# A change to a kernel

A Trainium2 kernel in Tile for eight cores. Each change is traced through the code before it is run; then its result is given, and at the end why.

## The inputs

From the reference program:

~~~python
D_MODEL = 1024
BATCH = 1
SEQ = 2048
DEPTH = 1
CTX_LEN = 256
GRID_W = 64
MIX_W = 2 * D_MODEL
SSD_W = MIX_W // 2
HY_W = MIX_W - SSD_W
SSD_HEADDIM = 64
SSD_HEADS = SSD_W // SSD_HEADDIM
SSD_GROUPS = 2
SSD_STATE = 128
SSD_CONV = 3
CHUNK = 128
HY_CONV = 3
HY_EMB = 33
HY_BANDS = (HY_EMB - 1) // 2
HY_FILT_W = 64
HY_TARGET = 1e-2
HY_FAST_PCT = 0.3
HY_SLOW_PCT = 1.5
HY_MIN_DECAY = math.log(HY_TARGET) / HY_SLOW_PCT
HY_MAX_DECAY = math.log(HY_TARGET) / HY_FAST_PCT
EPS = 1e-6
XBC_W = SSD_W + 2 * SSD_GROUPS * SSD_STATE
COL_ZS = 0
COL_XBC = COL_ZS + SSD_W
COL_DT = COL_XBC + XBC_W
COL_ZH = COL_DT + 2 * SSD_HEADS
COL_HY = COL_ZH + HY_W
IN_W = COL_HY + 3 * HY_W
kernel_name = 'hymba_ssd_hyena_prefix_dit'
~~~

The reference program's inputs, by name, type and shape, before any split over the cores:

~~~text
x: bfloat16 [1, 2048, 1024]
c: bfloat16 [1, 1024]
ctx: bfloat16 [1, 256, 1024]
c_ctx: bfloat16 [1024]
norm_w: bfloat16 [1, 1024]
ada_w: bfloat16 [1, 1024, 3072]
ada_b: bfloat16 [1, 3072]
w_in: bfloat16 [1, 1024, 6688]
ssd_conv_w: bfloat16 [1, 3, 1536]
ssd_conv_b: bfloat16 [1, 1536]
dt_bias: bfloat16 [1, 2, 16]
a_log: bfloat16 [1, 2, 16]
d_skip: bfloat16 [1, 2, 16]
hy_conv_w: bfloat16 [1, 3, 3072]
hy_conv_b: bfloat16 [1, 3072]
filt_w1: bfloat16 [1, 33, 64]
filt_b1: bfloat16 [1, 64]
filt_w2: bfloat16 [1, 64, 64]
filt_b2: bfloat16 [1, 64]
filt_w3: bfloat16 [1, 64, 64]
filt_b3: bfloat16 [1, 64]
filt_w4: bfloat16 [1, 64, 2048]
filt_freq: bfloat16 [1, 64]
hy_bias: bfloat16 [1, 1024]
gnorm_w: bfloat16 [1, 2048]
w_out: bfloat16 [1, 2048, 1024]
final_norm_w: bfloat16 [1024]
~~~

## The kernel

This version passes the check below. Parts that the changes do not touch are left out, as marked.

~~~python
import math
import numpy as np
import concourse.bass as bass
from concourse import mybir
import concourse.tile as tile
from concourse.libnrt import CoreAddress, logical_to_physical_core_id, get_dma_mask_from_physical
BF = mybir.dt.bfloat16
F32 = mybir.dt.float32
AF = mybir.ActivationFunctionType
OP = mybir.AluOpType
ALL = [list(range(8))]
EPS = 1e-6
W8 = ("core_a", "core_b", "hbm")
C_ZS, C_XBC, C_DT, C_ZH, C_HY = 0, 1024, 2560, 2592, 3616
def input_shard_spec():
    return {
        "x": (None, W8, None),
        "ctx": (None, W8, None),
        "ada_w": (None, None, W8),
        "ada_b": (None, W8),
        "dt_bias": (None, None, W8),
        "a_log": (None, None, W8),
        "d_skip": (None, None, W8),
        "hy_bias": (None, W8),
    }
def fft_consts():
# ... lines 27 to 32 left out
    for b in range(32):
        q[:, b, 0] = np.cos(2 * np.pi * n1 * b / 64)
        q[:, b, 1] = -np.sin(2 * np.pi * n1 * b / 64) if b else np.cos(np.pi * n1)
    for m in range(4):
        F1[m, :, :, :, m] = q
# ... lines 38 to 49 left out
    R = np.zeros((128, 64))
    I = np.zeros((128, 64))
# ... lines 52 to 58 left out
    sp[:, 1, 0], sp[:, 1, 64] = 0, 0
    w = np.full(32, 2.0)
    w[0] = 1.0
    Mi[0:32, 0, 0:64] = w[:, None] * np.cos(th0).T
    Mi[64:96, 0, 0:64] = -w[:, None] * np.sin(th0).T
    Mi[64, 0, 0:64] = np.cos(np.pi * n2)
    Mi[32:64, 0, 64:128] = 2 * np.cos(th3).T
    Mi[96:128, 0, 64:128] = -2 * np.sin(th3).T
    G1 = np.zeros((2, 32, 32))
    for b in range(32):
        G1[0, b] = (2 if b else 1) * np.cos(2 * np.pi * n1 * b / 64) / 4096
        G1[1, b] = (-2 * np.sin(2 * np.pi * n1 * b / 64) if b else np.cos(np.pi * n1)) / 4096
    G = np.zeros((2, 64, 2, 32))
    for m in range(2):
        G[m, :, m, :] = G1.reshape(64, 32)
    return (F1.reshape(128, 256), Mu.reshape(128, -1), Mi.reshape(128, -1),
            sp.reshape(128, -1), G.reshape(128, 64))
def perm_positions():
    j, m, n1 = np.meshgrid(np.arange(16), np.arange(4), np.arange(32), indexing="ij")
    return (64 * n1 + 4 * j + m).reshape(-1)
def kernel(tc, ins, outs):
    nc = tc.nc
    out = outs[0]
    V, A, P, T = nc.vector, nc.scalar, nc.gpsimd, nc.tensor
    pid = nc.partition_id()
    bf = np.dtype("float32")
    import ml_dtypes
    bfn = ml_dtypes.bfloat16
    F1, Mu, Mi, sp, G = fft_consts()
    L = 2048
    pos = perm_positions()
# ... lines 90 to 92 left out
    ph = (f * wv).astype(np.float64)
    feats = np.concatenate([t[:, None], np.cos(ph), -np.sin(ph)], axis=1).astype(np.float32)
    feats_p = np.ascontiguousarray(feats[pos].T)
    negt = np.ascontiguousarray(-t[pos].reshape(16, 128).T)
    deltas = np.abs(np.linspace(math.log(1e-2) / 1.5, math.log(1e-2) / 0.3, 1024, dtype=np.float32))
    k = np.arange(128)
# ... lines 99 to 101 left out
    lt = (k[:, None] < k[None, :]).astype(np.float32)
    masks = np.concatenate([le, ge, gt, lt, np.eye(128, dtype=np.float32)], axis=1)
    sgn = np.ones((128, 1), np.float32)
    sgn[:64] = -1.0
    d_F1 = nc.inline_tensor(F1.astype(bfn), name="cF1")
    Mu3 = Mu.reshape(128, 32, 128)
    Mu3 = np.concatenate([Mu3, -Mu3[:, :, 0:64]], axis=2).reshape(128, -1)
    d_Mu = nc.inline_tensor(Mu3.astype(bfn), name="cMu")
    d_Mi = nc.inline_tensor(Mi.astype(bfn), name="cMi")
    d_sp = nc.inline_tensor(sp.astype(bfn), name="csp")
    d_G = nc.inline_tensor(G.astype(bfn), name="cG")
    d_feat = nc.inline_tensor(feats_p, name="cfeat")
    d_negt = nc.inline_tensor(np.concatenate([negt, sgn], axis=1), name="cnegt")
    d_delta = nc.inline_tensor(deltas.reshape(1, 1024), name="cdelta")
    d_mask = nc.inline_tensor(masks.astype(bfn), name="cmask")
    from contextlib import ExitStack
    with ExitStack() as es:
        cp = es.enter_context(tc.sbuf_pool(name="cp", bufs=1))
        xp = es.enter_context(tc.sbuf_pool(name="xp", bufs=1))
        wk = es.enter_context(tc.sbuf_pool(name="wk", bufs=2))
        pp = es.enter_context(tc.psum_pool(name="pp", bufs=1))
        share = dict(win="A", x0="A", yo1="A", sdf="BC", zz="hpv", stt="BC", of0="hpv", of1="BC", yg1="xdt", x1="D", ys="D", o1_0="D",
                     yh="E", o1_1="E", cl="E", cvb="H", y2_1="A", xn="F", u="F", yg0="F", h3g="G", xcg="G", XTu="G", y2_0="G", xs="I", yo0="I",
                     w_bc="xdt", bc_in="hpv", w_dta="xsc", dl="BCc", cnn="junk", xdc="junk", cn="BC", ada_w="hpv", gb="src0", fnw="src1", craw="feat", gath0="H", gath1="cM")
        def sb(shape, dt, name):
            return cp.tile(shape, dt, name=name, tag=share.get(name, name))
        def wt(shape, dt, tag, bufs=2):
            return wk.tile(shape, dt, name=tag, tag=tag, bufs=bufs)
        def ps(tag, shape=(128, 512), dt=F32, bufs=None):
            if tag == "yT":
                return pp.tile(list(shape), dt, name="yT", tag="yT", bufs=2)
            return pp.tile(list(shape), dt, name=tag, tag="ps", bufs=6)
        SY, AC, PO = nc.sync, nc.scalar, nc.gpsimd
        class gated:
            def __init__(self, on):
                self.on = on
            def __enter__(self):
                state["gate"] = self.on
            def __exit__(self, *a):
                state["gate"] = None
        state = {"gate": None}
        sync_dma = SY.dma_start
        def ld(**kw):
            i = sync_dma(**kw)
            if state["gate"] is not None:
                a, b = (getattr(q, "ins", q) for q in (i, state["gate"]))
                tc.add_manual_dep(a, b.name, mybir.DependencyInfo(mybir.DependencyClass.Sync, mybir.DependencyReason.SCHED_ONLY), reason="gate")
            return i
        ada_w = sb([128, 8, 384], BF, "ada_w")
        xl = sb([128, 2, 1024], BF, "xl")
        cl = sb([32, 1024], BF, "cl")
        cvec = sb([128, 2, 8], BF, "cvec")
        adab = sb([128, 3], BF, "adab")
# ... lines 155 to 165 left out
        SY.dma_start(out=ada_w[:], in_=ins["ada_w"][0].rearrange("(k p) c -> p k c", p=128))
        PO.dma_start(out=cl[:], in_=ins["ctx"][0])
        AC.dma_start(out=adab[:], in_=ins["ada_b"][0].rearrange("(i p) -> p i", p=128))
        SY.dma_start(out=xl[:], in_=ins["x"][0].rearrange("(t p) d -> p t d", p=128))
# ... lines 170 to 198 left out
        def ldw(name, col, eng):
            w = cp.tile([128, 8, 128], BF, name=name, tag="w", bufs=4)
            ld(out=w[:], in_=w_in[:, :, bass.ds(pid * 128 + col, 128)])
            return w
        w_dt = sb([128, 8, 2, 2], BF, "w_dt")
        w_dta = sb([128, 8, 32], BF, "w_dta")
        def f32(src, shape, name):
            o = sb(shape, F32, name)
            V.tensor_copy(o[:], src[:])
            return o
        neghalf = sb([128, 2], F32, "neghalf")
        V.memset(neghalf[:], -0.5)
        def rsqrt_mean(dst, ssum, n, np_=128):
            w = ssum.shape[-1]
            V.tensor_scalar(dst, ssum, 1.0 / n, EPS, OP.mult, OP.add)
            P.tensor_tensor(dst, dst, neghalf[0:np_, 0:w], OP.pow)
        svec = sb([128, 8, 2], BF, "svec")
# ... lines 216 to 222 left out
        rc = sb([32, 1], F32, "rc")
        xn = sb([128, 2, 1024], BF, "xn")
        src0 = sb([128, 8, 160], BF, "src0")
        src1 = sb([128, 8, 128], BF, "src1")
        xg0 = xp.tile([128, 8, 8, 160], BF, name="xg0", offset=0)
        xg1 = xp.tile([128, 8, 8, 128], BF, name="xg1", offset=20480)
        sc1 = sb([64, 1], F32, "sc1")
        sc2 = sb([64, 3], F32, "sc2")
        MAGIC = 1.5 * 2.0 ** 23
        h3 = sb([64, 256], BF, "h3")
        h3g = sb([64, 8, 256], BF, "h3g")
        win = sb([128, 16, 128], BF, "win")
        ENG = mybir.EngineType
        with tc.manual_schedule(engines={ENG.DVE, ENG.Activation}):
            A.activation(svec[:].rearrange("p k i -> p i k"), cvec[:], AF.Silu)
            adps = ps("mm")
            for i in range(3):
                for kk in range(8):
                    T.matmul(adps[:, 2 * i:2 * i + 2], ada_w[:, kk, 128 * i:128 * i + 128], svec[:, kk, :], start=kk == 0, stop=kk == 7)
            ad_i = V.tensor_tensor(ad[:], adps[:, 0:6].rearrange("p (i j) -> p i j", i=3), adab[:].unsqueeze(2).broadcast_to([128, 3, 2]), OP.add)
            with tc.collective(replica_groups=ALL, shared_outs=[adg[:]], sems=1) as cc:
                inc = cc.remote_dma_broadcast_einops(adg[:], ad[:].rearrange("p i j -> p (i j)"), remote_sem=cc.sems[0], repeat="R p f -> S p R f")
                cc.wait_inc(cc.sems[0], inc, acquire=[adg[:]])
            adv = adg[:].rearrange("p r (i j) -> p (r i) j", i=3)
            with gated(ad_i):
                ld(out=w_bc[:], in_=w_in[:, :, C_XBC + 1024:C_XBC + 1536])
                for i in range(4):
# ... lines 250 to 257 left out
                ld(out=w_dta[:], in_=w_in[:, :, C_DT:C_DT + 32])
            A.activation(junk[0:32, :], cl[:], AF.Square, accum_out=ssc[:])
            A.activation(junk[:], xl[:, 0, :], AF.Square, accum_out=ss[:, 0:1])
            junk2 = sb([128, 1024], BF, "cn")
            V.scalar_tensor_tensor(junk2[:], xl[:, 1, :], 1.0, xl[:, 1, :], OP.mult, OP.mult, accum_out=ss[:, 1:2])
            rsqrt_mean(rc[:], ssc[:], 1024, 32)
            rsqrt_mean(rx[:], ss[:], 1024)
            fw1f = f32(fw1, [33, 64], "fw1f")
            fbf = f32(fb, [64, 4], "fbf")
# ... lines 267 to 270 left out
            def layer(l):
                zp = ps("mm", (64, 256))
                T.matmul(zp[:], fw1f[:] if l == 0 else fw23f[:, l - 1, :], state["cur"][:], start=True, stop=True)
                yv = wt([64, 256], F32, "t1")
                rv = wt([64, 256], F32, "t2")
                V.tensor_scalar(yv[:], zp[:], sc1[:], sc2[:, l:l + 1], OP.mult, OP.add)
                V.tensor_scalar(rv[:], yv[:], MAGIC, MAGIC, OP.add, OP.subtract)
                V.tensor_tensor(yv[:], yv[:], rv[:], OP.subtract)
                hn = h3 if l == 2 else wt([64, 256], F32, "E")
                A.activation(hn[:], yv[:], AF.Sin, scale=6.283185)
                state["cur"] = hn
# ... lines 282 to 296 left out
            def modulate(dst, src, kk, eng):
                if eng is V:
                    return V.tensor_scalar(dst, src, asc[:, kk, 0:1], adv[:, kk, 0:1], OP.mult, OP.add)
                return A.activation(dst, src, AF.Identity, scale=asc[:, kk, 0:1], bias=adv[:, kk, 0:1])
# ... lines 301 to 313 left out
        with tc.collective(replica_groups=ALL, shared_outs=[xg0[:], xg1[:], h3g[:]], sems=3) as cc:
            inc = cc.remote_dma_broadcast_einops(xg0[:].rearrange("p r k t -> p r (k t)"), src0[:].rearrange("p k t -> p (k t)"), remote_sem=cc.sems[0], repeat="R p f -> S p R f")
            inc1 = cc.remote_dma_broadcast_einops(xg1[:].rearrange("p r k t -> p r (k t)"), src1[:].rearrange("p k t -> p (k t)"), remote_sem=cc.sems[1], repeat="R p f -> S p R f")
            inc2 = cc.remote_dma_broadcast_einops(h3g[:], h3[:], remote_sem=cc.sems[2], repeat="R p f -> S p R f")
            cc.wait_inc(cc.sems[0], inc, acquire=[xg0[:]])
            cc.wait_inc(cc.sems[1], inc1, acquire=[xg1[:]])
            cc.wait_inc(cc.sems[2], inc2, acquire=[h3g[:]])
        with gated(last_src):
            ld(out=skp[:], in_=ins["hy_bias"][0:1, :])
# ... lines 323 to 336 left out
        xcg = sb([128, 8, 256], BF, "xcg")
        ones = sb([128, 128], BF, "ones")
# ... lines 339 to 341 left out
        with tc.issue_after(last_src.ins):
# ... lines 343 to 349 left out
            for q in range(4):
                for t3 in range(3):
                    V.tensor_scalar(dgc[:, q, t3, :], ident, scwf[:, t3:t3 + 1] if q == 0 else hcwf[:, q - 1, t3:t3 + 1], None, OP.mult)
        def flat(ap):
            return ap.rearrange("p a b -> p (a b)")
        hold = {}
        def g_bc():
            cvs = []
            cvb = sb([128, 4, 4, 64], F32, "cvb")
            def fin(i):
                A.activation(bc_in[:, 4 * (i % 2), 256 * (i // 2):256 * (i // 2) + 256], flat(cvs[i]), AF.Silu)
            for i in range(4):
                g, isc = i % 2, i // 2
                o = ps("mm", (128, 288))
# ... lines 364 to 379 left out
            od = ps("mm", (128, 2, 32))
# ... lines 381 to 393 left out
            with tc.collective(replica_groups=ALL, shared_outs=[bc32[:]], sems=1, stream="b") as cc:
                inc = cc.remote_dma_broadcast_einops(bc32[:], bc_in32[:], remote_sem=cc.sems[0], rearrange="R p S f -> S p R f")
                cc.wait_inc(cc.sems[0], inc, acquire=[bc32[:]])
            yield
        def Bc(ch):
            return bc[:, ch // 2, 128 * (ch % 2):128 * (ch % 2) + 128]
        def Cc(ch):
            return bc[:, ch // 2, 256 + 128 * (ch % 2):384 + 128 * (ch % 2)]
        HH = sb([128, 2, 32, 128], BF, "H")
# ... lines 403 to 407 left out
                o = ps("mm", (128, 2, 256))
# ... lines 409 to 425 left out
        def g_filt():
            sdf = sb([128, 2, 16, 128], BF, "sdf")
            sf, df = sdf[:, 0], sdf[:, 1]
            for j2 in range(8):
                hp = ps("mm", (128, 2, 2, 128))
                for jj in range(2):
                    T.matmul(flat(hp[:, jj]), h3v[:, 2 * j2 + jj, :], flat(fw4sd[:]), start=True, stop=True)
                V.tensor_tensor(sdf[:, :, 2 * j2:2 * j2 + 2, :].rearrange("p u j c -> p j u c"), hp[:],
                                win[:, 2 * j2:2 * j2 + 2, :].unsqueeze(2).broadcast_to([128, 2, 2, 128]), OP.mult)
                if j2 == 0:
                    h0 = ps("mm", (1, 128))
                    T.matmul(h0[:], h3v[:, 0, 0:1], fw4[:, 0, :], start=True, stop=True)
                    V.tensor_tensor(sf[0:1, 0, :], h0[:], skp[:], OP.add)
                    V.tensor_copy(df[0:1, 0, :], h0[:])
                if j2 % 2:
                    yield
            for XT, H, which in ((sf, Hr, 0), (df, Hi, 1)):
                res = []
                yield from g_fwd(XT, res)
                A2 = res[0]
                for b4 in range(8):
                    o = ps("mm", (128, 4, 128))
                    for bb in range(4):
                        b = 4 * b4 + bb
                        if b == 0:
                            T.matmul(o[:, bb, :], csp[:, which, :], A2[:, b, :], start=True, stop=True)
                            continue
                        T.matmul(o[0:64, bb, :], cMu[:, b, 64 * which:64 * which + 64], A2[:, b, :], start=True, stop=True)
                    if b4 == 0:
                        A.activation(H[:, 0, :], o[:, 0, :], AF.Copy, scale=1.0 - 2 * which)
                    lo = 0 if b4 else 1
                    if b4 % 2 == 0:
                        V.tensor_scalar(H[0:64, 4 * b4 + lo:4 * b4 + 4, :], o[0:64, lo:4], 1.0 - 2 * which, None, OP.mult)
                    else:
                        A.activation(H[0:64, 4 * b4:4 * b4 + 4, :], o[0:64], AF.Copy, scale=1.0 - 2 * which)
                    if b4 % 4 == 3:
                        lo = 1 if b4 == 3 else 16
                        SY.dma_start(out=H[64:128, lo:4 * b4 + 4, :], in_=H[0:64, lo:4 * b4 + 4, :])
                    if b4 % 2:
                        yield
        def proj(w, c, rh):
            o = ps("mm", (128, 512))
            for kk in range(8):
                if c == 0:
                    rhs = xg0[:, 4 * rh:4 * rh + 4, kk, 32:160]
                else:
                    rhs = xg1[:, 4 * rh:4 * rh + 4, kk, :]
                T.matmul(o[:], w[:, kk, :], rhs, start=kk == 0, stop=kk == 7)
            return o
        def tview(tl, c, rh):
            return tl[:, 1024 * c + 512 * rh:1024 * c + 512 * rh + 512]
        def g_conv(w, q, fin):
            pend = None
            def conv(c, rh, yb):
                o2 = ps("mm", (128, 8, 64))
                T.matmul(o2[:], dgc[:, q, 1, :], yb[:], start=True, stop=False, skip_group_check=True)
                T.matmul(o2[:, :, 1:64], dgc[:, q, 0, :], yb[:, :, 0:63], start=False, stop=False, skip_group_check=True)
                T.matmul(o2[:, :, 0:63], dgc[:, q, 2, :], yb[:, :, 1:64], start=False, stop=True, skip_group_check=True)
                fin(c, rh, flat(o2[:]))
# ... lines 485 to 495 left out
        def g_gate(w, dst):
            for c in range(2):
                for rh in range(2):
                    o = proj(w, c, rh)
                    A.activation(tview(dst, c, rh), o[:], AF.Silu)
                    yield
        def tok(tl, ch):
            off = 1024 * (ch % 2) + 128 * (ch // 2)
            return tl[:, off:off + 128]
        xs = sb([128, 2048], BF, "xs")
# ... lines 506 to 517 left out
        gwf = sb([128, 2], F32, "gwf")
        dsum = sb([128, 1], F32, "dsum")
        def g_dt():
            P.tensor_copy(xcg[:].rearrange("p k (r t) -> p k r t", r=8), xg0[:, :, :, 0:32].rearrange("p r k t -> p k r t"))
            with tc.issue_after(hold["last_bc"].ins):
                V.tensor_copy(gwf[:], gw[:])
                V.tensor_tensor(dsum[:], dsk[:, 0:1], dsk[:, 1:2], OP.add)
            yield from g_conv(w_xs, 0, lambda c, rh, o: A.activation(tview(xs, c, rh), o, AF.Silu, bias=scbf[:]))
            dtp = ps("mm", (128, 2, 4))
            for m in range(2):
                for kk in range(8):
                    T.matmul(dtp[:, m, :], xcg[:, kk, 128 * m:128 * m + 128], w_dt[:, kk].rearrange("p d h -> p (d h)"), start=kk == 0, stop=kk == 7)
            bias = dtb[:].rearrange("p d h -> p (d h)")
            V.tensor_tensor(dt[:, 16:18], dtp[:], bias.unsqueeze(1).broadcast_to([128, 2, 4]), OP.add)
            V.tensor_tensor(dt[:, 0:16].rearrange("p (r t) e -> p r t e", t=2), bc32[:, :, 292:300].rearrange("p r (t e) -> p r t e", t=2),
                            bias.unsqueeze(1).unsqueeze(1).broadcast_to([128, 8, 2, 4]), OP.add)
            V.tensor_scalar(dn[:], dt[:], -1.0, None, OP.mult)
            V.tensor_tensor(dn[:], dt[:], dn[:], OP.min)
            o = ps("mm", (128, 256))
            for kk in range(8):
                T.matmul(o[:], w_xs[:, kk, :], xcg[:, kk, :], start=kk == 0, stop=kk == 7)
            V.tensor_copy(craw[:].rearrange("p i (r t) -> p i r t", r=8), bc[:, :, 512:576].rearrange("p r (i t) -> p i r t", i=2))
            V.tensor_copy(cpar[:].rearrange("p i t -> p (i t)"), bc[:, 0, 576:584])
            cvs = []
            for src, w0, w1, w2, b in ((o[:], scwf[:, 0:1], scwf[:, 1:2], scwf[:, 2:3], scbf[:]),
                                       *((craw[:, i, :], cpar[:, i, 0:1], cpar[:, i, 1:2], cpar[:, i, 2:3], cpar[:, i, 3:4]) for i in range(2))):
                cv = wt([128, 256], F32, "cvx", bufs=3)
                A.activation(cv[:], src, AF.Identity, bias=b, scale=w1)
                V.scalar_tensor_tensor(cv[:, 1:256], src[:, 0:255], w0, cv[:, 1:256], OP.mult, OP.add)
                V.scalar_tensor_tensor(cv[:, 0:255], src[:, 1:256], w2, cv[:, 0:255], OP.mult, OP.add)
                cvs.append(cv)
            yield
            for cv, dst in zip(cvs, (xsc[:], BCc[:, 0, :], BCc[:, 1, :])):
                A.activation(dst, cv[:], AF.Silu)
            A.activation(dn[:], dn[:], AF.Exp)
            A.activation(aneg[:], alg[:].rearrange("p d h -> p (d h)"), AF.Exp)
            A.activation(dn[:], dn[:], AF.Ln, bias=1.0)
            V.scalar_tensor_tensor(dt[:], dt[:], 0.0, dn[:], OP.max, OP.add)
            V.scalar_tensor_tensor(abf[:], dt[:], -1.0, aneg[:].unsqueeze(1).broadcast_to([128, 18, 4]), OP.mult, OP.mult)
            yield
            cum = ps("mm", (128, 5, 72))
            ab2 = abf[:].rearrange("p c e -> p (c e)")
            for i, m in enumerate([mk[:, 2, :], mk[:, 3, :], mk[:, 0, :], mk[:, 1, :], ones[:]]):
                T.matmul(cum[:, i, :], m, ab2, start=True, stop=True)
            cmv = cum[:].rearrange("p i (c d h) -> p i c d h", d=2, h=2)
            tev = te[:].rearrange("p c (d h) -> p c d h", d=2)
            for d in range(2):
                A.activation(tev[:, :, d, :], cmv[:, d, :, d, :], AF.Exp)
                A.activation(eev[:, :, d, :], cmv[:, 2 + d, :, d, :], AF.Exp)
            A.activation(dec[:].rearrange("p c e -> p (c e)"), cum[:, 4, :], AF.Exp)
            yield
        def g_states():
            xdt = hold["xdt"] = sb([128, 16, 2, 128], BF, "xdt")
            stt = hold["stt"] = sb([128, 18, 256], BF, "stt")
            xdc = sb([128, 2, 2, 128], BF, "xdc")
            pend = None
            def fin(c0, n, bt, xe):
                for q2 in range(0, n, 2):
                    so = ps("ss", (128, 2, 256))
                    for q in range(2):
                        T.matmul(so[:, q, :], bt[:, q2 + q, :], xe[:, q2 + q, :], start=True, stop=True)
                    A.activation(stt[:, c0 + q2:c0 + q2 + 2, :], so[:], AF.Copy)
            for grp in ([16, 17], [0, 1, 2, 3], [12, 13, 14, 15], [4, 5, 6, 7], [8, 9, 10, 11]):
                n, c0 = len(grp), grp[0]
                xt = ps("tp", (128, 4, 2, 128), BF)
                for q, ch in enumerate(grp):
                    if ch < 16:
                        xc, bcc = tok(xs, ch), Bc(ch)
                    else:
                        xc, bcc = xsc[:, 128 * (ch - 16):128 * (ch - 15)], BCc[:, 0, 128 * (ch - 16):128 * (ch - 15)]
                    T.transpose(xt[:, q, 0, :], xc, ident)
                    T.transpose(xt[:, q, 1, :], bcc, ident)
                bt = wt([128, 4, 128], BF, "bt", bufs=2)
                V.tensor_copy(bt[:, 0:n], xt[:, 0:n, 1, :])
                xd = xdc[:] if c0 == 16 else xdt[:, c0:c0 + n]
                for d in range(2):
                    V.tensor_tensor(xd[:, :, d, :].rearrange("p c (h q) -> p c h q", h=2),
                                    xt[:, 0:n, 0, :].rearrange("p c (h q) -> p c h q", h=2),
                                    dt[:, c0:c0 + n, 2 * d:2 * d + 2].unsqueeze(3).broadcast_to([128, n, 2, 64]), OP.mult)
                xe = wt([128, 4, 256], BF, "am", bufs=2)
                P.tensor_tensor(xe[:, 0:n].rearrange("p c (e q) -> p (c e) q", e=4), xd.rearrange("p c d (h q) -> p (c d h) q", h=2),
                                te[:, c0:c0 + n].rearrange("p c e -> p (c e)").unsqueeze(2).broadcast_to([128, 4 * n, 64]), OP.mult)
                yield
                if pend:
                    fin(*pend)
                pend = (c0, n, bt, xe)
            yield
            fin(*pend)
            hold["hpv"] = stt
            orders = [[16, 17] + list(range(16)), [17, 16] + list(range(15, -1, -1))]
            prevs = [stt[:, orders[d][0], 128 * d:128 * d + 128] for d in range(2)]
            for n in range(1, 18):
                for d in range(2):
                    ch, prev = orders[d][n], prevs[d]
                    if n < 17:
                        nxt = wt([128, 128], F32, f"st{d}", bufs=3)
                        for h in range(2):
                            hs, dc = slice(64 * h, 64 * h + 64), dec[:, ch, 2 * d + h:2 * d + h + 1]
                            V.scalar_tensor_tensor(nxt[:, hs], prev[:, hs], dc, stt[:, ch, 128 * d + 64 * h:128 * d + 64 * h + 64], OP.mult, OP.add)
                    if ch < 16:
                        P.tensor_copy(stt[:, ch, 128 * d:128 * d + 128], prev)
                    prevs[d] = nxt[:]
            yield
        gb = []
        def g_gb():
            gb.append(sb([128, 1024], BF, "gb"))
            for hf in range(2):
                o = ps("mm")
                for kk in range(4):
                    dg = wt([128, 128], BF, "dg")
                    with tc.issue_after(hold["last_bc"].ins):
                        V.tensor_scalar(dg[:], ident, adv[:, 16 + 4 * hf + kk, 0:1], None, OP.mult)
                    T.matmul(o[:, 128 * kk:128 * kk + 128], ones[:], dg[:], start=True, stop=True)
                A.activation(gb[0][:, 512 * hf:512 * hf + 512], o[:], AF.Copy)
                yield
        x1 = sb([128, 2048], BF, "x1")
        u = sb([128, 2048], BF, "u")
        uw = u[:].rearrange("p (q r c a) -> p c a r q", r=8, c=2, a=2)
        def fin_v(c, rh, o):
            o2 = o.rearrange("p (r a q) -> p a r q", r=4, a=2)
            for a in range(2):
                V.scalar_tensor_tensor(uw[:, c, a, 4 * rh:4 * rh + 4], o2[:, a], hcbf[:, 2:3],
                                       tview(x1, c, rh).rearrange("p (r a q) -> p a r q", r=4, a=2)[:, a], OP.add, OP.mult)
        def g_x1v():
            yield from g_conv(w_x1, 2, lambda c, rh, o: A.activation(tview(x1, c, rh), o, AF.Identity, bias=hcbf[:, 1:2]))
            yield from g_conv(w_v, 3, fin_v)
        def g_spec():
            XTu = sb([128, 16, 128], BF, "XTu")
            uv = u[:].rearrange("p (j q) -> p j q", j=16)
            for j8 in range(2):
                o = ps("tp", (128, 8, 128), BF)
                for j in range(8):
                    T.transpose(o[:, j, :], uv[:, 8 * j8 + j], ident)
                V.tensor_copy(XTu[:, 8 * j8:8 * j8 + 8, :], o[:])
                yield
            res = []
            yield from g_fwd(XTu, res)
            A2 = res[0]
            Y = hold["Y"] = wt([128, 32, 128], BF, "big8", bufs=2)
            for b4 in range(8):
                o1 = ps("mm", (128, 4, 128))
                o2 = ps("mm", (128, 4, 128))
                for bb in range(4):
                    b = 4 * b4 + bb
                    T.matmul(o1[:, bb, :], cMu[:, b, 0:128], A2[:, b, :], start=True, stop=True)
                for bb in range(4):
                    b = 4 * b4 + bb
                    T.matmul(o2[:, bb, :], cMu[:, b, 64:192], A2[:, b, :], start=True, stop=True)
                t1 = wt([128, 4, 128], BF, "t1")
                t2 = wt([128, 4, 128], BF, "t2")
                V.tensor_tensor(t1[:], o1[:], Hr[:, 4 * b4:4 * b4 + 4, :], OP.mult)
                V.tensor_tensor(t2[:], o2[:], Hi[:, 4 * b4:4 * b4 + 4, :], OP.mult)
                P.tensor_tensor(Y[:, 4 * b4:4 * b4 + 4, :], t1[:], t2[:], OP.add)
                yield
        yg32 = [None, None]
        yo32 = [None, None]
        rrs = [None, None]
        def exchange(i):
            yo32[i] = sb([128, 8, 130], F32, f"yo{i}")
            with tc.collective(replica_groups=ALL, shared_outs=[yo32[i][:]], sems=1, stream=f"y{i}") as cc:
                inc = cc.remote_dma_broadcast_einops(yo32[i][:], yg32[i][:], remote_sem=cc.sems[0], rearrange="R p S f -> S p R f")
                cc.wait_inc(cc.sems[0], inc, acquire=[yo32[i][:]])
            sst = wt([128, 2], F32, "sst")
            V.tensor_reduce(sst[:], yo32[i][:, :, 128:130].rearrange("p r e -> p e r"), axis=mybir.AxisListType.X, op=OP.add)
            rrs[i] = wt([128, 2], F32, "rr")
            rsqrt_mean(rrs[i][:], sst[:], 1024)
        def g_ssd(zs):
            xdt, hpv = hold["xdt"], hold["hpv"]
            ys = sb([128, 2048], BF, "ys")
            yg32[0] = sb([128, 8, 130], F32, "yg0")
            yg = yg32[0][:].bitcast(BF)
            y2 = sb([128, 2048], BF, "y2_0")
            pend = []
            yTs = {}
            def close(c4):
                sl = slice(512 * c4, 512 * c4 + 512)
                V.scalar_tensor_tensor(ys[:, sl], xs[:, sl], dsum[:], yTs[c4][:], OP.mult, OP.add)
                V.tensor_tensor(ys[:, sl], ys[:, sl], zs[:, sl], OP.mult)
                c, r4 = c4 // 2, 4 * (c4 % 2)
                V.tensor_scalar(yg[:, r4:r4 + 4, 128 * c:128 * c + 128], ys[:, sl].rearrange("p (r t) -> p r t", r=4), gwf[:, 0:1], None, OP.mult)
                A.activation(y2[:, sl], ys[:, sl], AF.Square)
            def sums(c4):
                c, r4 = c4 // 2, 4 * (c4 % 2)
                so = ps("mm", (128, 4))
                for q in range(4):
                    T.matmul(so[:, q:q + 1], y2[:, 512 * c4 + 128 * q:512 * c4 + 128 * q + 128], ones[:, 0:1], start=True, stop=True)
                V.tensor_copy(yg32[0][:, r4:r4 + 4, 128 + c], so[:])
            def fin(c4, cq, ch, M, ti):
                if cq == 0:
                    yTs[c4] = ps("yT", (128, 512))
                yc = yTs[c4][:, 128 * cq:128 * cq + 128]
                for h in range(2):
                    for d in range(2):
                        T.matmul(yc[64 * h:64 * h + 64, :], xdt[:, ch, d, 64 * h:64 * h + 64], M[:, d, h, :], start=d == 0, stop=False, skip_group_check=True)
                for d in range(2):
                    T.matmul(yc, ti[:, d].rearrange("p h q -> p (h q)"), ident, start=False, stop=d == 1, skip_group_check=True)
                if cq == 3:
                    close(c4)
            for c4 in range(4):
                for cq in range(4):
                    ch = 8 * (c4 % 2) + 2 * cq + c4 // 2
                    if cq % 2 == 0:
                        am = wt([128, 2, 2, 2, 128], BF, "am", bufs=2)
                        c0 = 8 * (c4 % 2) + 2 * cq + c4 // 2
                        for d in range(2):
# ... lines 723 to 725 left out
                    for d in range(2):
                        T.matmul(flat(sg[:, d]), mk[:, 2 + d, :], flat(am[:, cq % 2, d]), start=True, stop=True)
                    gi = ps("tp", (128, 512))
                    T.matmul(gi[:, 0:128], Bc(ch), Cc(ch), start=True, stop=True)
                    T.matmul(gi[:, 128:384], Cc(ch), hpv[:, ch, :], start=True, stop=True)
                    E = wt([128, 2, 2, 128], BF, "E")
                    A.activation(E[:], sg[:], AF.Exp)
                    gm = wt([128, 2, 128], BF, "gm")
                    V.tensor_tensor(gm[:], gi[:, 0:128].unsqueeze(1).broadcast_to([128, 2, 128]), mk[:, 0:2, :], OP.mult)
                    ti = wt([128, 2, 2, 64], BF, "ti", bufs=3)
                    V.tensor_tensor(ti[:], gi[:, 128:384].rearrange("p (d h q) -> p d h q", d=2, h=2),
                                    eev[:, ch].unsqueeze(3).broadcast_to([128, 2, 2, 64]), OP.mult)
                    M = wt([128, 2, 2, 128], BF, "M", bufs=3)
# ... lines 739 to 750 left out
            sums(3)
            exchange(0)
            yield
        def g_x0(zh):
            x0 = hold["x0"] = sb([128, 2048], BF, "x0")
            yield from g_conv(w_x0, 1, lambda c, rh, o: V.scalar_tensor_tensor(tview(x0, c, rh), o, hcbf[:, 0:1], tview(zh, c, rh), OP.add, OP.mult))
        def g_inv():
            Y, x0 = hold["Y"], hold["x0"]
            Bs = wt([128, 64, 2, 32], BF, "big8", bufs=2)
            for b4 in range(8):
                o = ps("mm", (128, 4, 2, 64))
                for bb in range(4):
                    T.matmul(o[:, bb].rearrange("p r n -> p (r n)"), Y[:, 4 * b4 + bb, :], cMi[:, 4 * b4 + bb, :], start=True, stop=True)
                dst = Bs[:, :, :, 4 * b4:4 * b4 + 4].rearrange("p n r b -> p r n b")
                src = o[:].rearrange("p b r n -> p r n b")
                for rr_ in range(2):
                    if b4 % 2:
                        A.activation(dst[:, rr_], src[:, rr_], AF.Copy)
                    else:
                        V.tensor_copy(dst[:, rr_], src[:, rr_])
                yield
            Bt = wt([128, 32, 128], BF, "big8", bufs=2)
            for b8 in range(4):
                o = ps("tp", (128, 8, 128), BF)
                for b in range(8):
                    m = 8 * b8 + b
                    T.transpose(o[:, b, :], Bs[:, 2 * m:2 * m + 2].rearrange("p n r b -> p (n r b)"), ident)
                V.tensor_copy(Bt[:, 8 * b8:8 * b8 + 8, :], o[:])
                yield
            yh = sb([128, 2048], BF, "yh")
            y2 = sb([128, 2048], BF, "y2_1")
            yg32[1] = sb([128, 8, 130], F32, "yg1")
            yg = yg32[1][:].bitcast(BF)
            for m8 in range(4):
                o = ps("mm", (128, 16, 32))
                for m in range(8):
                    T.matmul(flat(o[:, 2 * m:2 * m + 2, :]), Bt[:, 8 * m8 + m, :], cG[:], start=True, stop=True)
                for c in range(2):
                    dv = yh[:, 1024 * c:1024 * c + 1024].rearrange("p (r a n) -> p r a n", r=8, a=2)[:, :, :, 16 * m8:16 * m8 + 16]
                    xv = x0[:, 1024 * c:1024 * c + 1024].rearrange("p (r a n) -> p r a n", r=8, a=2)[:, :, :, 16 * m8:16 * m8 + 16]
                    ov = o[:].rearrange("p n (r c a) -> p c r a n", r=8, c=2)[:, c]
                    V.tensor_tensor(dv, ov, xv, OP.mult)
                if m8 < 3:
                    yield
            for c in range(2):
                sl = slice(1024 * c, 1024 * c + 1024)
                V.tensor_scalar(yg[:, :, 128 * c:128 * c + 128], yh[:, sl].rearrange("p (r t) -> p r t", r=8), gwf[:, 1:2], None, OP.mult)
                A.activation(y2[:, sl], yh[:, sl], AF.Square)
            yield
            so = ps("mm", (128, 2, 8))
            for b in range(16):
                T.matmul(so[:, b // 8, b % 8:b % 8 + 1], y2[:, 128 * b:128 * b + 128], ones[:, 0:1], start=True, stop=True)
            V.tensor_copy(yg32[1][:, :, 128:130].rearrange("p s t -> p t s"), so[:])
            exchange(1)
            yield
        def g_oproj(i, tt, wo, o1):
            for hf in range(2):
                o = ps("mm")
                yv = yo32[i][:].bitcast(BF)
                for R in range(8):
                    T.matmul(o[:], yv[:, R, 128 * tt:128 * tt + 128], wo[:, 8 * i + R, 512 * hf:512 * hf + 512], start=R == 0, stop=R == 7)
                sl = slice(512 * hf, 512 * hf + 512)
                tg = wt([128, 512], F32, "am")
                V.scalar_tensor_tensor(tg[:], o[:], rrs[i][:, tt:tt + 1], gb[0][:, sl], OP.mult, OP.mult)
                V.tensor_tensor(o1[:, sl], tg[:], xl[:, tt, sl] if i == 0 else o1[:, sl], OP.add)
                yield
        def drive(*gens):
            live = list(gens)
            while live:
                for it in list(live):
                    g, n = it
                    for _ in range(n):
                        try:
                            next(g)
                        except StopIteration:
                            live.remove(it)
                            break
        def take(g, n):
            for _ in range(n):
                if next(g, "end") == "end":
                    return
        with tc.manual_schedule(engines={ENG.PE, ENG.Activation}):
            drive((g_bc(), 1))
            with gated(hold["last_bc"]):
                w_x1 = ldw("w_x1", C_HY + 1024, SY)
                w_v = ldw("w_v", C_HY + 2048, SY)
                ld(out=cM[:, 0:6144], in_=d_Mu[:, :])
                w_x0 = ldw("w_x0", C_HY, SY)
                cG = sb([128, 64], BF, "cG")
                ld(out=cG[:], in_=d_G[:, :])
                ld(out=cM[:, 6144:10240], in_=d_Mi[:, :])
            filt, gdt, gx = g_filt(), g_dt(), g_x1v()
            take(gdt, 2)
            for _ in range(3):
                take(filt, 1)
                take(gdt, 1)
            while True:
                take(filt, 4)
                take(gx, 1)
                if next(gdt, "end") == "end":
                    break
            gst = g_states()
            n = 0
            while True:
                if next(gst, "end") == "end":
                    break
                n += 1
                take(filt, 4)
                if n > 2:
                    take(gx, 1)
            drive((filt, 2), (gx, 1))
            drive((g_gb(), 1))
            w_zs = ldw("w_zs", C_ZS, SY)
            w_zh = ldw("w_zh", C_ZH, SY)
            spec = g_spec()
            zz = sb([128, 2, 2048], BF, "zz")
            zs, zh = zz[:, 0], zz[:, 1]
            def g_z():
                yield from g_gate(w_zs, zs)
                yield from g_gate(w_zh, zh)
            drive((spec, 2), (g_z(), 1))
            wo = xp.tile([128, 16, 1024], BF, name="wo", offset=0)
            def g_x0inv():
                yield from g_x0(zh)
                wor = ins["w_out"][0].rearrange("(k p) c -> p k c", p=128)
                for i in range(4):
                    SY.dma_start(out=wo[:, 4 * i:4 * i + 4, :], in_=wor[:, 4 * i:4 * i + 4, :])
                yield from g_inv()
            tail = g_x0inv()
            ssd = g_ssd(zs)
            n = 0
            while True:
                if next(ssd, "end") == "end":
                    break
                n += 1
                if n % 2 == 0 or n > 12:
                    take(tail, 1)
            fnw = sb([128, 1024], BF, "fnw")
            SY.dma_start(out=fnw[:], in_=ins["final_norm_w"][:].unsqueeze(0).broadcast_to([128, 1024]))
            o1t = [sb([128, 1024], F32, f"o1_{tt}") for tt in range(2)]
            def g_os():
                for tt in range(2):
                    yield from g_oproj(0, tt, wo, o1t[tt])
            drive((tail, 3), (g_os(), 1))
            gath = []
            for tt in range(2):
                g32 = sb([128, 4096], F32, f"gath{tt}")
                gath.append(g32[:].bitcast(BF).rearrange("p (r d) -> p r d", r=8))
            ofs = []
            for tt in range(2):
                o1 = o1t[tt]
                fs = wt([128, 2], F32, "fs")
                fj = sb([128, 1024], BF, "junk")
                hf = 0
                for _ in g_oproj(1, tt, wo, o1):
                    sl = slice(512 * hf, 512 * hf + 512)
                    A.activation(fj[:, sl], o1[:, sl], AF.Square, accum_out=fs[:, hf:hf + 1])
                    V.tensor_tensor(o1[:, sl], o1[:, sl], fnw[:, sl], OP.mult)
                    hf += 1
                fr = wt([128, 1], F32, "frr")
                V.tensor_tensor(fr[:], fs[:, 0:1], fs[:, 1:2], OP.add)
                rsqrt_mean(fr[:], fr[:], 1024)
                of = sb([128, 1024], BF, f"of{tt}")
                V.tensor_scalar(of[:, 0:512], o1[:, 0:512], fr[:], None, OP.mult)
                A.activation(of[:, 512:1024], o1[:, 512:1024], AF.Copy, scale=fr[:])
                ofs.append(of)
        orv = out[0].rearrange("(r t p) d -> t p r d", r=8, t=2)
        for tt in range(2):
            with tc.collective(replica_groups=ALL, shared_outs=[gath[tt]], sems=2, stream=f"o{tt}") as cc:
                for arm in tc.SwitchCoreId([mybir.EngineType.Pool], n=128):
                    l0 = arm.logical - arm.logical % 8
                    to = logical_to_physical_core_id(l0, arm.node_id_4)
                    peer = CoreAddress.from_physical(to)
                    R = arm.logical % 8
                    if R:
                        for hf in range(2):
                            sl = slice(512 * hf, 512 * hf + 512)
                            cc.remote_dma(gath[tt][:, hf * 4 + R // 2, 512 * (R % 2):512 * (R % 2) + 512], ofs[tt][:, sl], remote_sem=cc.sems[hf],
                                          pid=peer.pnc, routing_id=peer.rid, dma_engine_mask=get_dma_mask_from_physical(arm.pa.phys, to))
                    else:
                        cc.wait_entry_barrier(synchronizes=[gath[tt]])
                        tot = 0
                        for q in range(1, 8):
                            fr_ = logical_to_physical_core_id(l0 + q, arm.node_id_4)
                            tot += bin(get_dma_mask_from_physical(fr_, to)).count("1")
                        for hf in range(2):
                            cc.wait_inc(cc.sems[hf], tot, acquire=[gath[tt][:, 4 * hf:4 * hf + 4]])
            with tc.If(pid == 0):
                SY.dma_start(out=orv[tt, :, 0], in_=ofs[tt][:])
                for hf in range(2):
                    gv = gath[tt][:, 4 * hf:4 * hf + 4].rearrange("p a (b d) -> p (a b) d", b=2)
                    SY.dma_start(out=orv[tt, :, 1:8, 512 * hf:512 * hf + 512], in_=gv[:, 1:8])
~~~

## The check

Each version is built for the chip and then run in the instruction-level simulator with its race detector on. The run must end, and the outputs must be finite and agree with the reference within bounds. A version can fail by a data race, a semaphore race, a deadlock, NaN or inf, wrong values, a read of memory that it has not written, or a refusal by the build. The simulator fills memory that was never written with NaN and refuses most reads of bytes that still belong to an earlier tile. Tile gives a tile its slot at its first write; tiles of one tag take their slots in the order in which the code first writes them, while other ready work may be reordered; a deadlock over slots is found when the kernel is built.

## Change 1, to the kernel above

~~~diff
--- before.py
+++ after.py
@@ -71,6 +71,7 @@
     G = np.zeros((2, 64, 2, 32))
     for m in range(2):
         G[m, :, m, :] = G1.reshape(64, 32)
+    G = G.reshape(2, 64, 2, 8, 2, 2).transpose(0, 1, 4, 2, 3, 5)
     return (F1.reshape(128, 256), Mu.reshape(128, -1), Mi.reshape(128, -1),
             sp.reshape(128, -1), G.reshape(128, 64))
 def perm_positions():
@@ -672,6 +673,7 @@
         yg32 = [None, None]
         yo32 = [None, None]
         rrs = [None, None]
+        rrh = [None, None]
         def exchange(i):
             yo32[i] = sb([128, 8, 130], F32, f"yo{i}")
             with tc.collective(replica_groups=ALL, shared_outs=[yo32[i][:]], sems=1, stream=f"y{i}") as cc:
@@ -694,7 +696,7 @@
                 V.scalar_tensor_tensor(ys[:, sl], xs[:, sl], dsum[:], yTs[c4][:], OP.mult, OP.add)
                 V.tensor_tensor(ys[:, sl], ys[:, sl], zs[:, sl], OP.mult)
                 c, r4 = c4 // 2, 4 * (c4 % 2)
-                V.tensor_scalar(yg[:, r4:r4 + 4, 128 * c:128 * c + 128], ys[:, sl].rearrange("p (r t) -> p r t", r=4), gwf[:, 0:1], None, OP.mult)
+                A.activation(yg[:, r4:r4 + 4, 128 * c:128 * c + 128], ys[:, sl].rearrange("p (r t) -> p r t", r=4), AF.Copy, scale=gwf[:, 0:1])
                 A.activation(y2[:, sl], ys[:, sl], AF.Square)
             def sums(c4):
                 c, r4 = c4 // 2, 4 * (c4 % 2)
@@ -775,43 +777,62 @@
                 for b in range(8):
                     m = 8 * b8 + b
                     T.transpose(o[:, b, :], Bs[:, 2 * m:2 * m + 2].rearrange("p n r b -> p (n r b)"), ident)
-                V.tensor_copy(Bt[:, 8 * b8:8 * b8 + 8, :], o[:])
+                if b8 % 2:
+                    A.activation(Bt[:, 8 * b8:8 * b8 + 8, :], o[:], AF.Copy)
+                else:
+                    V.tensor_copy(Bt[:, 8 * b8:8 * b8 + 8, :], o[:])
                 yield
             yh = sb([128, 2048], BF, "yh")
             y2 = sb([128, 2048], BF, "y2_1")
-            yg32[1] = sb([128, 8, 130], F32, "yg1")
-            yg = yg32[1][:].bitcast(BF)
-            for m8 in range(4):
-                o = ps("mm", (128, 16, 32))
-                for m in range(8):
-                    T.matmul(flat(o[:, 2 * m:2 * m + 2, :]), Bt[:, 8 * m8 + m, :], cG[:], start=True, stop=True)
-                for c in range(2):
-                    dv = yh[:, 1024 * c:1024 * c + 1024].rearrange("p (r a n) -> p r a n", r=8, a=2)[:, :, :, 16 * m8:16 * m8 + 16]
-                    xv = x0[:, 1024 * c:1024 * c + 1024].rearrange("p (r a n) -> p r a n", r=8, a=2)[:, :, :, 16 * m8:16 * m8 + 16]
-                    ov = o[:].rearrange("p n (r c a) -> p c r a n", r=8, c=2)[:, c]
-                    V.tensor_tensor(dv, ov, xv, OP.mult)
-                if m8 < 3:
-                    yield
-            for c in range(2):
+            yg32[1] = sb([128, 2, 8, 65], F32, "yg1")
+            yo32[1] = sb([128, 2, 8, 65], F32, "yo1")
+            def last(c, m16):
+                o = ps("mm", (128, 32, 16))
+                for m in range(16):
+                    T.matmul(flat(o[:, 2 * m:2 * m + 2, :]), Bt[:, 16 * m16 + m, :], cG[:, 32 * c:32 * c + 32], start=True, stop=True)
+                dv = yh[:, 1024 * c:1024 * c + 1024].rearrange("p (q n) -> p q n", n=64)[:, :, 32 * m16:32 * m16 + 32]
+                xv = x0[:, 1024 * c:1024 * c + 1024].rearrange("p (q n) -> p q n", n=64)[:, :, 32 * m16:32 * m16 + 32]
+                V.tensor_tensor(dv, o[:].rearrange("p n q -> p q n"), xv, OP.mult)
+            def gate(c):
                 sl = slice(1024 * c, 1024 * c + 1024)
-                V.tensor_scalar(yg[:, :, 128 * c:128 * c + 128], yh[:, sl].rearrange("p (r t) -> p r t", r=8), gwf[:, 1:2], None, OP.mult)
                 A.activation(y2[:, sl], yh[:, sl], AF.Square)
-            yield
-            so = ps("mm", (128, 2, 8))
-            for b in range(16):
-                T.matmul(so[:, b // 8, b % 8:b % 8 + 1], y2[:, 128 * b:128 * b + 128], ones[:, 0:1], start=True, stop=True)
-            V.tensor_copy(yg32[1][:, :, 128:130].rearrange("p s t -> p t s"), so[:])
-            exchange(1)
+                V.tensor_scalar(yg32[1][:, c].bitcast(BF)[:, :, 0:128], yh[:, sl].rearrange("p (r t) -> p r t", r=8), gwf[:, 1:2], None, OP.mult)
+            def send(c):
+                so = ps("mm", (128, 8))
+                for b in range(8):
+                    T.matmul(so[:, b:b + 1], y2[:, 1024 * c + 128 * b:1024 * c + 128 * b + 128], ones[:, 0:1], start=True, stop=True)
+                V.tensor_copy(yg32[1][:, c, :, 64], so[:])
+                with tc.collective(replica_groups=ALL, shared_outs=[yo32[1][:, c]], sems=1, stream=f"h{c}") as cc:
+                    inc = cc.remote_dma_broadcast_einops(yo32[1][:, c], yg32[1][:, c], remote_sem=cc.sems[0], rearrange="R p S f -> S p R f")
+                    cc.wait_inc(cc.sems[0], inc, acquire=[yo32[1][:, c]])
+                sst = wt([128, 1], F32, "sst")
+                V.tensor_reduce(sst[:], yo32[1][:, c, :, 64], axis=mybir.AxisListType.X, op=OP.add)
+                rrh[c] = wt([128, 1], F32, "rr")
+                rsqrt_mean(rrh[c][:], sst[:], 1024)
+            last(0, 0)
+            yield
+            last(0, 1)
+            gate(0)
+            yield
+            last(1, 0)
+            yield
+            send(0)
+            yield
+            last(1, 1)
+            gate(1)
+            yield
+            yield
+            send(1)
             yield
         def g_oproj(i, tt, wo, o1):
             for hf in range(2):
                 o = ps("mm")
-                yv = yo32[i][:].bitcast(BF)
+                yv = (yo32[1][:, tt] if i else yo32[0][:]).bitcast(BF)
                 for R in range(8):
-                    T.matmul(o[:], yv[:, R, 128 * tt:128 * tt + 128], wo[:, 8 * i + R, 512 * hf:512 * hf + 512], start=R == 0, stop=R == 7)
+                    T.matmul(o[:], yv[:, R, 0:128] if i else yv[:, R, 128 * tt:128 * tt + 128], wo[:, 8 * i + R, 512 * hf:512 * hf + 512], start=R == 0, stop=R == 7)
                 sl = slice(512 * hf, 512 * hf + 512)
                 tg = wt([128, 512], F32, "am")
-                V.scalar_tensor_tensor(tg[:], o[:], rrs[i][:, tt:tt + 1], gb[0][:, sl], OP.mult, OP.mult)
+                V.scalar_tensor_tensor(tg[:], o[:], rrh[tt][:] if i else rrs[0][:, tt:tt + 1], gb[0][:, sl], OP.mult, OP.mult)
                 V.tensor_tensor(o1[:, sl], tg[:], xl[:, tt, sl] if i == 0 else o1[:, sl], OP.add)
                 yield
         def drive(*gens):
@@ -841,25 +862,22 @@
                 ld(out=cM[:, 6144:10240], in_=d_Mi[:, :])
             filt, gdt, gx = g_filt(), g_dt(), g_x1v()
             take(gdt, 2)
-            for _ in range(3):
-                take(filt, 1)
+            for n in range(3):
+                take(filt, 1 + n // 2)
                 take(gdt, 1)
             while True:
                 take(filt, 4)
                 take(gx, 1)
                 if next(gdt, "end") == "end":
                     break
+            drive((g_gb(), 1))
             gst = g_states()
-            n = 0
             while True:
                 if next(gst, "end") == "end":
                     break
-                n += 1
                 take(filt, 4)
-                if n > 2:
-                    take(gx, 1)
-            drive((filt, 2), (gx, 1))
-            drive((g_gb(), 1))
+                take(gx, 1)
+            drive((filt, 4), (gx, 1))
             w_zs = ldw("w_zs", C_ZS, SY)
             w_zh = ldw("w_zh", C_ZH, SY)
             spec = g_spec()
@@ -868,10 +886,19 @@
             def g_z():
                 yield from g_gate(w_zs, zs)
                 yield from g_gate(w_zh, zh)
-            drive((spec, 2), (g_z(), 1))
+            gz, gx0 = g_z(), g_x0(zh)
+            take(gz, 6)
+            n = 0
+            while True:
+                if next(spec, "end") == "end":
+                    break
+                n += 1
+                if n % 4 == 0:
+                    take(gz, 1)
+            drive((gz, 1))
             wo = xp.tile([128, 16, 1024], BF, name="wo", offset=0)
             def g_x0inv():
-                yield from g_x0(zh)
+                yield from gx0
                 wor = ins["w_out"][0].rearrange("(k p) c -> p k c", p=128)
                 for i in range(4):
                     SY.dma_start(out=wo[:, 4 * i:4 * i + 4, :], in_=wor[:, 4 * i:4 * i + 4, :])
@@ -896,8 +923,10 @@
             for tt in range(2):
                 g32 = sb([128, 4096], F32, f"gath{tt}")
                 gath.append(g32[:].bitcast(BF).rearrange("p (r d) -> p r d", r=8))
-            ofs = []
-            for tt in range(2):
+        ofs = []
+        orv = out[0].rearrange("(r t p) d -> t p r d", r=8, t=2)
+        for tt in range(2):
+            with tc.manual_schedule(engines={ENG.PE, ENG.Activation}):
                 o1 = o1t[tt]
                 fs = wt([128, 2], F32, "fs")
                 fj = sb([128, 1024], BF, "junk")
@@ -914,8 +943,6 @@
                 V.tensor_scalar(of[:, 0:512], o1[:, 0:512], fr[:], None, OP.mult)
                 A.activation(of[:, 512:1024], o1[:, 512:1024], AF.Copy, scale=fr[:])
                 ofs.append(of)
-        orv = out[0].rearrange("(r t p) d -> t p r d", r=8, t=2)
-        for tt in range(2):
             with tc.collective(replica_groups=ALL, shared_outs=[gath[tt]], sems=2, stream=f"o{tt}") as cc:
                 for arm in tc.SwitchCoreId([mybir.EngineType.Pool], n=128):
                     l0 = arm.logical - arm.logical % 8
~~~

### Trace

1. The diff in order.
   - `G` is reshaped and transposed before `G.reshape(128, 64)`: column order only.
   - `rrh` is a new two-entry list.
   - `close` writes `yg` by `A.activation(..., AF.Copy, scale=gwf[:, 0:1])` instead of on Vector.
   - The `Bt` copies alternate between ACT and Vector.
   - `g_inv` tail: `yg1` and `yo1` become `[128, 2, 8, 65]`. `last`, `gate` and `send` work per half `c`, in the order last(0,0), last(0,1), gate(0), last(1,0), send(0), last(1,1), gate(1), send(1). Tags: A (`x0`, `y2_1`, `yo1`), E (`yh`), xdt (`yg1`), and work tags `sst` and `rr`.
   - `g_oproj` reads `yo32[1][:, tt]` and `rrh[tt]`.
   - The driver shifts `filt`, `gx`, `g_gb`, `gz` and the creation of `gx0`.
   - The final loop interleaves output math, under one `manual_schedule` per `tt`, with the output collectives.

2. `G`. Does the new column order fit `last`? The 32 values of n1 split as (r 8, c 2, a 2), as the removed view `"p n (r c a)"` had it. After `transpose(0, 1, 4, 2, 3, 5)` the axes are (m, 64, c, m', r, a), so a column is 32c + 16m' + 2r + a. `cG[:, 32 * c:32 * c + 32]` is then two n values of 16 (r a) values, which fills `flat(o[:, 2 * m:2 * m + 2, :])`. First trip m=0, m16=0: n 0 and 1; middle m=8: n 16 and 17; last m=15, m16=1: `Bt` index 31, local n 30 and 31, global 62 and 63. `o` is 32*16 = 512 fp32, one bank. `dv` views a half as (q 16, n 64), equal to the old (r 8, a 2, n 64). The values agree.

3. `close`. Is the ACT operand legal? `gwf` is an F32 `[128, 2]` tile, written in `g_dt`, and a per-partition pointer scale is a normal ACTIVATE operand. The output is SBUF bf16. The following Square reads the same `ys`. ACT waits on Vector's `ys`, whose inputs come from earlier code. The ACT copies into `Bt` read PSUM, which ACT may read.

4. Layout of the halves. `yg32[1][:, c]` is `[128, 8, 65]` fp32, as bf16 `[128, 8, 130]`. Columns 0:128 carry the data and fp32 column 64 (bf16 128:130) the sum. `gate` and `send` write both parts for all 8 r, and the collective sends 8 blocks. `g_oproj` reads `yv[:, R, 0:128]`, so every byte it reads is written.

5. Now the slots. The unchanged table has `x0="A", yo1="A"` and `y2_1="A"`, and `cp` is made with `bufs=1`. `sb` uses `tag=share.get(name, name)`. So `win`, `x0`, `y2_1` and `yo1` take turns in one slot; a tile gets it at its first write, once the tile before it has been released after its last access.

6. In the old code the turns followed the reads. The `m8` loop read all of `x0` through `xv`; only then did `A.activation(y2[:, sl], ...)` write `y2`. All 16 sum matmuls read `y2`; then `exchange(1)` wrote `yo1`.

7. Does the new order keep that? `gate(0)` runs after last(0,1) and has `A.activation(y2[:, sl], yh[:, sl], AF.Square)`: the first write of `y2_1`. At that point `x0` has had only its c=0 half read. Its remaining readers are last(1,0) and last(1,1), through `V.tensor_tensor(dv, o[:]..., xv, OP.mult)` with c=1. So that write of `y2` has to wait for last(1,1)'s Vector multiply.

8. Could last(1,1) simply run first? Its Vector multiply needs the 16 matmuls of last(1,1) on PE. The region is `tc.manual_schedule(engines={ENG.PE, ENG.Activation})`, so PE and ACT keep the code's order. PE order here is last(1,0), send(0), last(1,1). `send(0)` has `T.matmul(so[:, b:b + 1], y2[:, 1024 * c + ...], ones[:, 0:1], ...)`, which needs `y2` from gate(0). The Trainium skill's TensorE page says matmuls start and complete in program order, so hardware order gives no way for last(1,1) to pass send(0) either.

9. The loop closes: gate(0)'s Square waits for the release of `x0`; that waits for last(1,1)'s multiply; that waits for PE's last(1,1) matmuls; they stand behind send(0)'s matmuls; those wait for gate(0)'s Square. Does another slot help? No: tag A has one, and the diff leaves `share` alone. Is `y2` possibly already resident? No: `y2 = sb(...)` is a new tile, and its first write is gate(0).

10. A second turn on the same slot is also out of step: `send(0)` lets the collective first write `yo1`, while `y2`'s last reads are in send(1). That write must wait for send(1). By itself this need not cycle, as no PE matmul before send(1) in `g_inv` reads `yo1`, but it removes the intended overlap.

11. Remaining places. Tag `rr` has two buffers and now three tiles: `rrs[0]`, `rrh[0]`, `rrh[1]`. `rrh[1]` waits for the last `g_oproj(0, ...)` read of `rrs[0]`, on Vector, which is not under manual order; PE's projection for i=0 reads only `yo0` and `wo`, so no loop shows. `yg1` follows `xdt`, read by `fin` in `g_ssd`; part of `g_ssd` is left out, so the exact yield count is not formed here.

12. `g_gb` moved before `g_states`: it uses `adv`, `ones`, `ident` and `hold["last_bc"]`, all made earlier, and tag src0, whose earlier tile was sent in the first big exchange. `gx0` is only a generator object at creation; `hold["x0"]` is set when `g_x0inv` drives it, before `g_inv` reads it. `gz` starts before `spec` and writes `zz`; `g_x0` reads `zh` only after `drive((gz, 1))`. These close.

13. Final loop. `ofs[tt]` is written before the collective of the same `tt` reads it, and `gath` is made before the loop. Only the grouping into schedule regions changes.

14. Weighing. The arithmetic of the new halves is consistent, and the `rr` wait closes. The cycle of step 9 depends on printed lines only: one slot for tag A, `y2`'s first write ahead of `x0`'s last read, and a PE order with send(0) ahead of last(1,1). It does not depend on timing. Since slot waits are resolved when the kernel is built, the forecast is a deadlock found in the build, before any value is computed.

Verdict before the run: it deadlocks (chance of passing: 5 in 100).

### Result

The version deadlocked.

~~~text
concourse.bass_interp.DeadlockException: Deadlock detected!
Tile y2_1_2247 (needed by I-2286, InstActivation from kernel.py::798) is waiting for a slot of tag 'A' of pool 'cp' (bufs=1); all of that tag's slots are held by x0_1695.
If the tiles on a line above must be live at the same time, raise bufs= for their tag or give some of them another tag.
Core 0, ins I-2319, InstMatmult from kernel.py::803 deadlocked waiting for instruction I-2286, InstActivation from kernel.py::798 to complete in instruction I-2319
Core 0, ins I-2320, InstMatmult from kernel.py::803 deadlocked waiting for instruction I-2286, InstActivation from kernel.py::798 to complete in instruction I-2320
Core 0, ins I-2320, InstMatmult from kernel.py::803 deadlocked waiting for instruction I-2319, InstMatmult from kernel.py::803 to start in instruction I-2320
Core 0, ins I-2321, InstMatmult from kernel.py::803 deadlocked waiting for instruction I-2320, InstMatmult from kernel.py::803 to start in instruction I-2321
Core 0, ins I-2322, InstMatmult from kernel.py::803 deadlocked waiting for instruction I-2319, InstMatmu
~~~

## Trying a fix

Step 9 found this cycle: y2_1 (I-2286, the ACT Square of gate(0), line 798) wants tag A's slot, held by x0_1695; the line-803 matmuls I-2319 to I-2321 are send(0)'s, ahead of last(1,1). Both y2_1 and yo1 must come off x0's slot; tag H is dead after g_spec. The message is cut.

~~~diff
--- before.py
+++ after.py
@@ -122,5 +122,5 @@
         wk = es.enter_context(tc.sbuf_pool(name="wk", bufs=2))
         pp = es.enter_context(tc.psum_pool(name="pp", bufs=1))
-        share = dict(win="A", x0="A", yo1="A", sdf="BC", zz="hpv", stt="BC", of0="hpv", of1="BC", yg1="xdt", x1="D", ys="D", o1_0="D",
+        share = dict(win="A", x0="H", yo1="A", sdf="BC", zz="hpv", stt="BC", of0="hpv", of1="BC", yg1="xdt", x1="D", ys="D", o1_0="D",
                      yh="E", o1_1="E", cl="E", cvb="H", y2_1="A", xn="F", u="F", yg0="F", h3g="G", xcg="G", XTu="G", y2_0="G", xs="I", yo0="I",
                      w_bc="xdt", bc_in="hpv", w_dta="xsc", dl="BCc", cnn="junk", xdc="junk", cn="BC", ada_w="hpv", gb="src0", fnw="src1", craw="feat", gath0="H", gath1="cM")
@@ -755,5 +755,6 @@
             yield
         def g_x0(zh):
-            x0 = hold["x0"] = sb([128, 2048], BF, "x0")
+            hold["xy"] = sb([128, 2, 2048], BF, "x0")
+            x0 = hold["x0"] = hold["xy"][:, 0]
             yield from g_conv(w_x0, 1, lambda c, rh, o: V.scalar_tensor_tensor(tview(x0, c, rh), o, hcbf[:, 0:1], tview(zh, c, rh), OP.add, OP.mult))
         def g_inv():
@@ -784,5 +785,5 @@
                 yield
             yh = sb([128, 2048], BF, "yh")
-            y2 = sb([128, 2048], BF, "y2_1")
+            y2 = hold["xy"][:, 1]
             yg32[1] = sb([128, 2, 8, 65], F32, "yg1")
             yo32[1] = sb([128, 2, 8, 65], F32, "yo1")
~~~

x0 and y2 become the two halves of one 8192-byte tile in tag H, whose HH already takes 16384 bytes and is last read in g_spec. yo1 then follows win alone in tag A, and gath0 takes H after send(1). No space is added. The remaining risk is a hidden second wait, such as yg1 behind xdt or the two new collective streams; neither shows a cycle in the printed lines. Chance of passing: 77 in 100.

The patched version passed the check.

The patched version passed (not run on a chip), so the cycle is cured with the change whole and no order added between `x0` and `y2`. "Both y2_1 and yo1 must come off x0's slot" is too strong: `yo1` behind `x0` would likely only wait. "tag H is dead after g_spec" rests on left-out lines for `Hr` and `Hi`, and `gath0` uses H later. The entry `y2_1="A"` is now unused.

## Why change 1 failed

The deciding rule comes from how Tile gives out slots: with `bufs=1`, a new tile's first write waits for the old tile's last access, so that access must not depend on work that stands, on an engine kept in code order, behind an instruction that needs the new tile. Before the change, the `m8` loop finished every read of `x0` before `y2` was written, which kept tag A's turns in order.

On a chip. The build stops while the instructions are being ordered, so no program exists and nothing reaches a chip.

The trace in hindsight. The forecast was right, by the true cause. Steps 5 to 9 decided it, and the result confirms the tile, the tag and the holder. Step 10 is a delay, as it says; in the patched version `yo1` follows only `win` on tag A, so that wait is gone. Step 11 left the yield count of `g_ssd` open because its lines are left out; the patched version settles that doubt for the check, and also the `rr` turns, since it keeps both. The last sentence of step 13 is too narrow: besides regrouping, the diff merges the two loops, so the collective and the output store of `tt` 0 now stand before the arithmetic of `tt` 1 in the code; the result does not turn on it.

To carry over. When a stage is split into halves and interleaved under a kept engine order, check for each tag with no free slot whether a new tile's first write now precedes the last access of the tile whose slot it takes, and whether that access depends on work that stands behind a consumer of the new tile.
